# S5 output stage: building the Toeplitz blocks for two half-blocks at a time, with deeper coefficient buffering and a smaller DMA scratch area

A Trainium2 kernel in Tile, reviewed for correctness before it was run.

## The reference

~~~python
import math
import jax, jax.numpy as jnp
from jax import lax
import numpy as np
D_MODEL = 1024
BATCH = 1
SEQ = 1024
DEPTH = 1
PLE_DIM = 256
NORM_EPS = 1e-6
S5_WIDTH = 512
S5_GROUP = 16
S5_GROUPS = S5_WIDTH // S5_GROUP
S5_STATE = 64
S5_DT_MIN = 1e-3
S5_DT_MAX = 1e-1
LRU_WIDTH = 1280
LRU_HEADS = 10
LRU_HEAD_DIM = LRU_WIDTH // LRU_HEADS
LRU_C = 8.0
CONV_WIDTH = 4
IN_SPLITS = (
    S5_WIDTH,
    2 * S5_WIDTH,
    2 * S5_WIDTH + LRU_WIDTH,
    2 * S5_WIDTH + 2 * LRU_WIDTH,
    2 * S5_WIDTH + 2 * LRU_WIDTH + D_MODEL,
)
IN_COLS = 2 * S5_WIDTH + 2 * LRU_WIDTH + 2 * D_MODEL
kernel_name = 'hybrid_s5_rglru_gated_parallel'
def rms_norm(x, g):
    xf = x.astype(jnp.float32)
    y = xf * lax.rsqrt(jnp.mean(xf * xf, axis=-1, keepdims=True) + NORM_EPS)
    return (y * g.astype(jnp.float32)).astype(x.dtype)
def _linear_combine(e1, e2):
    a1, b1 = e1
    a2, b2 = e2
    return (a1 * a2, a2 * b1 + b2)
def s5_ssm(u, a_re, a_im, log_dt, b_re, b_im, c_re, c_im, d_skip):
    f32 = jnp.float32
    bsz, seqlen, _ = u.shape
    uf = u.astype(f32)
    ug = uf.reshape(bsz, seqlen, S5_GROUPS, S5_GROUP)
    lam = lax.complex(a_re.astype(f32), a_im.astype(f32))
    dt = jnp.exp(log_dt.astype(f32))[:, None]
    a_bar = jnp.exp(lam * dt)
    zoh = (a_bar - 1.0) / lam
    b = lax.complex(b_re.astype(f32), b_im.astype(f32))
    b_bar = zoh[..., None] * b
    bu = lax.complex(jnp.einsum('blgc,gnc->lbgn', ug, jnp.real(b_bar)),
                     jnp.einsum('blgc,gnc->lbgn', ug, jnp.imag(b_bar)))
    a_seq = jnp.broadcast_to(a_bar[None, None], (seqlen, 1, S5_GROUPS, S5_STATE))
    _, states = lax.associative_scan(_linear_combine, (a_seq, bu), axis=0)
    y = (jnp.einsum('lbgn,gcn->blgc', jnp.real(states), c_re.astype(f32))
         - jnp.einsum('lbgn,gcn->blgc', jnp.imag(states), c_im.astype(f32)))
    y = y.reshape(bsz, seqlen, S5_WIDTH) + d_skip.astype(f32) * uf
    return y.astype(u.dtype)
def causal_depthwise_conv(x, w, b):
    y = lax.conv_general_dilated(
        x, w[:, None, :].astype(x.dtype), window_strides=(1,),
        padding=[(CONV_WIDTH - 1, 0)],
        dimension_numbers=('NWC', 'WIO', 'NWC'),
        feature_group_count=x.shape[-1])
    return y + b
def rg_lru(x, w_a, b_a, w_x, b_x, lam):
    f32 = jnp.float32
    bsz, seqlen, _ = x.shape
    xf = x.astype(f32)
    xh = xf.reshape(bsz, seqlen, LRU_HEADS, LRU_HEAD_DIM)
    r = jax.nn.sigmoid(jnp.einsum('blhi,hij->blhj', xh, w_a.astype(f32)).reshape(bsz, seqlen, LRU_WIDTH)
                       + b_a.astype(f32))
    i = jax.nn.sigmoid(jnp.einsum('blhi,hij->blhj', xh, w_x.astype(f32)).reshape(bsz, seqlen, LRU_WIDTH)
                       + b_x.astype(f32))
    log_a = -LRU_C * r * jax.nn.softplus(-lam.astype(f32))
    a = jnp.exp(log_a)
    mult = jnp.sqrt(-jnp.expm1(2.0 * log_a))
    _, h = lax.associative_scan(_linear_combine, (a, mult * (i * xf)), axis=1)
    return h.astype(x.dtype)
def setup_inputs(seed: int = 0) -> dict:
    key = jax.random.key(seed)
    ks = jax.random.split(key, 32)
    f32 = jnp.float32
    def nrm(k, shape, scale):
        return jax.random.normal(k, shape, f32) * scale
    L, D, G, N, C, HD = DEPTH, D_MODEL, S5_GROUPS, S5_STATE, S5_GROUP, LRU_HEAD_DIM
    x = nrm(ks[0], (BATCH, SEQ, D), 1.0)
    p = nrm(ks[1], (DEPTH, BATCH, SEQ, PLE_DIM), 1.0)
    g_pre = 1.0 + nrm(ks[2], (L, D), 0.05)
    w_in = nrm(ks[3], (L, D, IN_COLS), D ** -0.5)
    s5_a_re = -0.5 + nrm(ks[4], (L, G, N), 0.01)
    s5_a_im = math.pi * jnp.arange(N, dtype=f32)[None, None, :] + nrm(ks[5], (L, G, N), 0.01)
    s5_log_dt = jax.random.uniform(ks[6], (L, G), f32, math.log(S5_DT_MIN), math.log(S5_DT_MAX))
    s5_b_re = nrm(ks[7], (L, G, N, C), C ** -0.5)
    s5_b_im = nrm(ks[8], (L, G, N, C), C ** -0.5)
    s5_c_re = nrm(ks[9], (L, G, C, N), N ** -0.5)
    s5_c_im = nrm(ks[10], (L, G, C, N), N ** -0.5)
    s5_d = nrm(ks[11], (L, S5_WIDTH), 1.0)
    w_glu = nrm(ks[12], (L, S5_WIDTH, 2 * S5_WIDTH), S5_WIDTH ** -0.5)
    w_bs = nrm(ks[13], (L, S5_WIDTH, D), S5_WIDTH ** -0.5)
    conv_w = nrm(ks[14], (L, CONV_WIDTH, LRU_WIDTH), CONV_WIDTH ** -0.5)
    conv_b = nrm(ks[15], (L, LRU_WIDTH), 0.01)
    lru_w_a = nrm(ks[16], (L, LRU_HEADS, HD, HD), HD ** -0.5)
    lru_b_a = nrm(ks[17], (L, LRU_WIDTH), 0.01)
    lru_w_x = nrm(ks[18], (L, LRU_HEADS, HD, HD), HD ** -0.5)
    lru_b_x = nrm(ks[19], (L, LRU_WIDTH), 0.01)
    a_c = jax.random.uniform(ks[20], (L, LRU_WIDTH), f32, 0.9, 0.999)
    sig = a_c ** (1.0 / LRU_C)
    lru_lambda = jnp.log(sig) - jnp.log1p(-sig)
    w_bl = nrm(ks[21], (L, LRU_WIDTH, D), LRU_WIDTH ** -0.5)
    w_out = nrm(ks[22], (L, D, D), D ** -0.5)
    g_post = 1.0 + nrm(ks[23], (L, D), 0.05)
    w_ple = nrm(ks[24], (L, PLE_DIM, D), PLE_DIM ** -0.5)
    w_ple_gate = nrm(ks[25], (L, D, D), D ** -0.5)
    return {
        'x': x, 'p': p, 'g_pre': g_pre, 'w_in': w_in,
        's5_a_re': s5_a_re, 's5_a_im': s5_a_im, 's5_log_dt': s5_log_dt,
        's5_b_re': s5_b_re, 's5_b_im': s5_b_im, 's5_c_re': s5_c_re, 's5_c_im': s5_c_im,
        's5_d': s5_d, 'w_glu': w_glu, 'w_bs': w_bs,
        'conv_w': conv_w, 'conv_b': conv_b,
        'lru_w_a': lru_w_a, 'lru_b_a': lru_b_a, 'lru_w_x': lru_w_x, 'lru_b_x': lru_b_x,
        'lru_lambda': lru_lambda, 'w_bl': w_bl, 'w_out': w_out, 'g_post': g_post,
        'w_ple': w_ple, 'w_ple_gate': w_ple_gate,
    }
def reference(x, p, g_pre, w_in, s5_a_re, s5_a_im, s5_log_dt, s5_b_re, s5_b_im,
              s5_c_re, s5_c_im, s5_d, w_glu, w_bs, conv_w, conv_b,
              lru_w_a, lru_b_a, lru_w_x, lru_b_x, lru_lambda, w_bl, w_out, g_post,
              w_ple, w_ple_gate):
    for i in range(DEPTH):
        h = rms_norm(x, g_pre[i])
        proj = h @ w_in[i]
        s5_x, s5_g, lru_x, lru_g, gate_s, gate_l = jnp.split(proj, IN_SPLITS, axis=-1)
        y_s = s5_ssm(s5_x, s5_a_re[i], s5_a_im[i], s5_log_dt[i], s5_b_re[i], s5_b_im[i],
                     s5_c_re[i], s5_c_im[i], s5_d[i])
        glu_a, glu_b = jnp.split(jax.nn.gelu(y_s) @ w_glu[i], 2, axis=-1)
        y_s = glu_a * jax.nn.sigmoid(glu_b) * jax.nn.silu(s5_g)
        z_s = y_s @ w_bs[i]
        c = causal_depthwise_conv(lru_x, conv_w[i], conv_b[i])
        y_l = rg_lru(c, lru_w_a[i], lru_b_a[i], lru_w_x[i], lru_b_x[i], lru_lambda[i])
        z_l = (y_l * jax.nn.silu(lru_g)) @ w_bl[i]
        merged = jax.nn.sigmoid(gate_s) * z_s + jax.nn.sigmoid(gate_l) * z_l
        x = x + rms_norm(merged @ w_out[i], g_post[i])
        x = x + (p[i] @ w_ple[i]) * jax.nn.sigmoid(x @ w_ple_gate[i])
    return x
_drawn_inputs = setup_inputs
def setup_inputs(seed=0):
    import zlib
    import numpy as np
    out = dict(_drawn_inputs(seed))
    spreads = {}
    factors = {'s5_a_re': 200.0,
     'lru_b_a': 40.976,
     'lru_b_x': 25.912,
     's5_a_im': 29.096,
     's5_log_dt': 31.104,
     's5_b_re': 40.144,
     's5_b_im': 40.672,
     's5_c_re': 40.568,
     's5_c_im': 39.968}
    for name, (base, spread) in spreads.items():
        noise = np.random.default_rng([zlib.crc32(name.encode()), seed]).standard_normal(out[name].shape)
        drawn = base * np.exp(spread * noise) if base else spread * noise
        out[name] = __import__('jax').numpy.asarray(drawn.astype(out[name].dtype))
    for name, factor in factors.items():
        out[name] = (out[name] * factor).astype(out[name].dtype)
    return out
~~~

## The kernel before

This version passed the check below.

Parts that the change does not touch are left out, as marked.

~~~python
import math
from contextlib import ExitStack
import concourse.bass as bass
import concourse.tile as tile
from concourse import mybir
from concourse._compat import with_exitstack
from concourse.masks import make_identity
F32 = mybir.dt.float32
F32R = mybir.dt.float32r
I32 = mybir.dt.int32
AF = mybir.ActivationFunctionType
ALU = mybir.AluOpType
PSUM = bass.MemoryType.PSUM
DRAM = bass.MemoryType.DRAM
P = 128
NT = 1024
HT = 512
ND = 8
NS = 4
NL = 10
EPS = 1e-6
MAGIC = 12582912.0
# ... lines 23 to 25 left out
TWO_PI = (6.28125, 0.0019340515136718750, 1.2552365660667419e-06, -4.6957524e-10)
CPAR = (("g_pre", 8), ("g_post", 8), ("lam", 10), ("b_a", 10), ("b_x", 10), ("conv_b", 10), ("conv_w", 40))
SPAR = (("a_re", 48), ("a_im", 48), ("log_dt", 48), ("d_skip", 32), ("b", 1024), ("c", 1024))
F_ROWS = (0, 1, 4, 2, 5, 3, 6, 7)
# ... lines 30 to 98 left out
BLOCKS, QUADS = weight_plan()
FIRST = ("O2",)
# ... lines 101 to 108 left out
LAST = chunk_users()
class Weights:
    RING = 6
    RAW = 4
    BY_DMA = ("w_bs", "w_out", "w_ple_gate")
    def __init__(self, ctx, tc, src):
        self.nc = tc.nc
        self.src = src
        self.rawp = ctx.enter_context(tc.tile_pool(name="wraw", bufs=self.RAW))
        self.tmp = ctx.enter_context(tc.tile_pool(name="wtmp", bufs=1))
        self.ring = ctx.enter_context(tc.tile_pool(name="wring", bufs=self.RING))
# ... lines 120 to 128 left out
    def load(self, c):
        if c[1] == 2:
            t = self.tmp.tile([P, 2 * P], F32, tag="rawg", name=f"wraw{self.loads}")
        else:
            t = self.rawp.tile([P, 8 * P], F32, tag="raw", name=f"wraw{self.loads}")
        self.loads += 1
        self.nc.sync.dma_start(t[:, :c[1] * P], self.src[:, c[0] * P:(c[0] + c[1]) * P])
        return t
    def fetch(self, upto):
# ... lines 138 to 148 left out
    def sum(self, upto):
        G = self.nc.gpsimd
        while len(self.ready) <= min(upto, len(QUADS) - 1):
# ... lines 152 to 157 left out
            def add(name, a, b, op, into=None):
                if into is None:
                    s[name] = self.tmp.tile([P, HT], F32, tag=name, name=f"w{name}_{i}")
# ... lines 161 to 167 left out
            if q[0] in FIRST:
                r0, r1 = (self.raws[c] for c in q[1:3])
                s.update(A11=r0[:, :HT], A12=r0[:, HT:], A21=r1[:, :HT], A22=r1[:, HT:])
            if q[0] == "O2":
                self.lows(i)
# ... lines 173 to 179 left out
    def make(self, upto):
        nc = self.nc
        while len(self.done) <= min(upto, len(QUADS) - 1):
# ... lines 183 to 185 left out
            t = self.ring.tile([P, 2, 4, P], F32R, tag="q", name=f"wq{i}")
            hi = t[:, 0].rearrange("p b m -> p (b m)")[:, :n * P]
            lo = t[:, 1].rearrange("p b m -> p (b m)")[:, :n * P]
            nc.scalar.activation(hi, src, AF.Copy)
            q = QUADS[i]
            if q[0] == "plain" and BLOCKS[q[1][0]][0] in self.BY_DMA and i < len(QUADS) - 2 * ND:
                nc.scalar.activation(lo, src, AF.Copy, scale=-1.0)
                nc.gpsimd.dma_start(lo.bitcast(F32), src, accum_op=ALU.add)
            else:
# ... lines 195 to 224 left out
):
    nc = tc.nc
    V, S, G, T = nc.vector, nc.scalar, nc.gpsimd, nc.tensor
    const = ctx.enter_context(tc.tile_pool(name="const", bufs=1))
    dram = ctx.enter_context(tc.tile_pool(name="dram", bufs=1, space=DRAM))
    px = ctx.enter_context(tc.tile_pool(name="px", bufs=2, space=PSUM))
    wide_ctx = ExitStack()
    pw2 = wide_ctx.enter_context(tc.tile_pool(name="pw2", bufs=3, space=PSUM))
    W = Weights(ctx, tc, w)
    pages = ctx.enter_context(tc.tile_pool(name="pages", bufs=1))
    page_pool = {i: pages for i in range(14)}
    def page(i, name, dt=F32R):
        return page_pool[i].tile([P, 2 * NT], dt, tag=f"pg{i}", name=name)
    ple_d = dram.tile([ND, P, NT], F32, name="ple_d")
    sgl_d = dram.tile([ND, P, NT], F32, name="sgl_d")
    sgs_d = dram.tile([ND, P, NT], F32, name="sgs_d")
    sil_d = dram.tile([NS, P, NT], F32, name="sil_d")
    ms_d = dram.tile([ND, P, NT], F32, name="ms_d")
    u_d = dram.tile([NS, 8, 16, 8, P], F32, name="u_d")
    y_d = dram.tile([NS, 8, 8, 16, P], F32, name="y_d")
    pt_d = dram.tile([2, 8, 32 * P], F32, name="pt_d")
    def cst(shape, name, value=None, dt=F32):
        t = const.tile(shape, dt, name=name)
# ... lines 248 to 251 left out
    ones = cst([P, P], "ones", 1.0)
    ident = cst([P, P], "ident")
    make_identity(nc, ident)
    halfpi = cst([P, 1], "halfpi", math.pi / 2)
    cp_t = cst([P, sum(n for _, n in CPAR)], "cp_t")
# ... lines 257 to 265 left out
    HALF = [slice(0, HT), slice(HT, NT)]
    def split(hi, lo, src, eng=None):
        S.activation(hi, src, AF.Copy)
        (eng or V).tensor_tensor(lo, src, hi.bitcast(F32), ALU.subtract)
    def three(ps, wb, xb, start, stop, more=False, xl_last=False):
        (wh, wl), (xh, xl) = wb, xb
        T.matmul(ps, wh, xh, start=start, stop=False, skip_group_check=more)
        for a, b in ((wl, xh), (wh, xl)) if xl_last else ((wh, xl), (wl, xh)):
            T.matmul(ps, a, b, start=False, stop=stop and a is (wh if xl_last else wl), skip_group_check=more)
    def wide(name):
        return pw2.tile([P, NT], F32, tag="pw2", name=name)
    def bank(name):
        return pp.tile([P, HT], F32, tag="pp", name=name)
# ... lines 279 to 299 left out
    def two(nk, rhs, name, pre=lambda k: None, ps=None):
# ... lines 301 to 315 left out
        return ps
    def rows(rhs, name, nk=ND, between=lambda q: False):
        ps = wide(f"ps_{name}")
        k, held = 0, 1
# ... lines 320 to 329 left out
    def tok_rstd(v, ssqs, n, name, res, diag):
        nch = n // P
        ps = px.tile([P, HT], F32, tag="px", name=f"pst_{name}")
# ... lines 333 to 346 left out
        for c in range(nch):
            V.tensor_scalar(diag[:, c, :], ident, r[:, c:c + 1], None, ALU.mult)
        yield
        for h in range(n // HT):
            pb = px.tile([P, HT], F32, tag="px", name=f"psb_{name}_{h}")
            for c in range(4):
                T.matmul(pb[:, c * P:(c + 1) * P], ones, diag[:, 4 * h + c, :], start=True, stop=True)
            res.append(pb)
        yield
# ... lines 356 to 393 left out
    def quarter(t):
        return t.rearrange("p (k n) -> p k n", n=HT)
    tc.swap_default_side()
    edge = ctx.enter_context(tc.tile_pool(name="edge", bufs=1))
    edge.tile([P, 120], F32, name="edge")
    s5x = ExitStack()
    sk = s5x.enter_context(tc.tile_pool(name="sk", bufs=1))
    pctx = ExitStack()
    prob = pctx.enter_context(tc.tile_pool(name="prob", bufs=1))
    pro = pctx.enter_context(tc.tile_pool(name="pro", bufs=1))
    x_half = [pool.tile([P, 4, NT], F32, name=f"xt{i}") for i, pool in enumerate((pro, prob))]
    def xt(k, s=slice(0, NT)):
        return x_half[k // 4][:, k % 4, s]
    def two_rows(i, name, dt=F32):
        return page(i, name, dt).rearrange("p (k n) -> p k n", k=2)
    sdp = two_rows(9, "sdp")
    ssq = sdp[:, 0]
    pf, p_hi, p_lo = two_rows(12, "pf"), two_rows(3, "p_hi", F32R), two_rows(6, "p_lo", F32R)
    sqs = [two_rows(i, f"sqs{i}") for i in (0, 1)]
    ple_sb = [two_rows(i, f"ple_sb{i}") for i in (4, 5, 13, 2)]
    scratch = page(8, "scratch", F32)
    NPAR = sum(n for _, n in SPAR)
    NPT = NPAR - 2048
    pt = scratch[:, :NPT]
    braw = page(7, "braw", F32)
    ET = mybir.EngineType
    ctx.enter_context(tc.manual_schedule(engines={ET.PE, ET.DVE, ET.Activation, ET.Pool}))
    sgn = sk.tile([P, 1], F32, name="sgn")
    bb = sk.tile([P, 512], F32, name="bb")
    d_skip = sk.tile([16, 32], F32, name="d_skip")
    r8 = sk.tile([P, 16], F32, name="r8")
    sinp = sk.tile([P, 160], F32, name="sinp")
    cosp = sk.tile([P, 160], F32, name="cosp")
    pw = sk.tile([P, 2, 9, 32], F32, name="pw")
    toep = sk.tile([P, 4, P], F32, name="toep")
    tq = sk.tile([P, 4, 32], F32, name="tq")
    G.memset(toep, 0.0)
    G.memset(sgn, 1.0)
    G.memset(sgn[64:], -1.0)
    warm = px.tile([P, HT], F32, tag="px", name="warm")
    for _ in range(8):
        T.matmul(warm[:, :P], ones, ones, start=True, stop=True)
    def load_x(ks):
        for k in ks:
            nc.sync.dma_start(xt(k), x[k * P:(k + 1) * P, :])
    W.fetch(0)
    for k in range(2):
        for h in range(2):
            (nc.sync if k or h else nc.scalar).dma_start(pf[:, k, HALF[h]], p[k * P:(k + 1) * P, HALF[h]])
    load_x(range(0, 3))
    W.fetch(1)
    load_x(range(3, 6))
    W.fetch(2)
    load_x(range(6, 8))
    nc.sync.dma_start(cp_t, cpar)
    W.fetch(3)
    nc.sync.dma_start(pt, spar[:, :NPT])
    W.fetch(4)
    def weights(upto):
        W.make(upto)
        W.lows(upto)
# ... lines 455 to 464 left out
    pw_r, pw_i = pw[:, 0], pw[:, 1]
    bb_1 = g32(bb)
    def s5_params():
        used = [NPT]
# ... lines 469 to 541 left out
        for n in (1, 2, 4):
            yield
            br = pw_r[:, n:n + 1, :].to_broadcast([P, n, 32])
            bi = pw_i[:, n:n + 1, :].to_broadcast([P, n, 32])
            ar, ai = pw_r[:, 1:1 + n, :], pw_i[:, 1:1 + n, :]
            dr, di = pw_r[:, 1 + n:1 + 2 * n, :], pw_i[:, 1 + n:1 + 2 * n, :]
# ... lines 548 to 575 left out
        def wide(t, sign):
            if sign:
                s_ = take(32)
                G.tensor_tensor(s_, t, sgn.to_broadcast([P, 32]), ALU.mult)
                t = s_
            return t.unsqueeze(2).to_broadcast([P, 32, 16])
        yield
        pzt = page(3, "pzt", F32)
        pz, pt_ = (pzt[:, 512 * i:512 * i + 512].rearrange("p (r j g) -> p r j g", r=2, j=8) for i in range(2))
        z_r, z_i = (t.unsqueeze(1).to_broadcast([P, 8, 32]) for t in (zr, zi))
        rv, iv = (t[:, 7::-1, :] for t in (pw_r, pw_i))
        def powers_zoh():
# ... lines 588 to 592 left out
            V.tensor_tensor(pz[:, 1], pz[:, 1], pt_[:, 1], ALU.add)
            V.tensor_tensor(pz[:, 1], pz[:, 1], sgn.unsqueeze(2).to_broadcast([P, 8, 32]), ALU.mult)
        turned.extend((powers_zoh, pzt))
        yield
        b1, b2, bt = (g32(braw[:, 512 * j:512 * j + 512]) for j in range(3))
        zrb, zis = wide(zr, False), wide(zi, True)
        G.tensor_tensor(bb_1, b1, zrb, ALU.mult)
        G.tensor_tensor(bt, b2, zis, ALU.mult)
        G.tensor_tensor(bb_1, bb_1, bt, ALU.subtract)
    turned = []
    def turn():
        pzt = turned[1]
        ps = px.tile([P, HT], F32, tag="px", name="pwT")
        for n in range(4):
            T.transpose(ps[:, n * P:(n + 1) * P], pzt[:, n * P:(n + 1) * P], ident)
        pzs = pzt[:, 1024:1536]
        S.activation(pzs, ps, AF.Copy)
        nc.sync.dma_start(pt_d.rearrange("r (h q) (g n) -> (q g) (r h) n", h=2, n=P),
                          pzs.rearrange("p (m n) -> p m n", n=P))
    prep = s5_params()
# ... lines 613 to 630 left out
    stats = tok_rstd(pro.tile([P, 4 * ND], F32, name="rs_pre"), ssqs, NT, "pre", rb, sdp[:, 1])
# ... lines 632 to 635 left out
    def h_hi(k):
        for h in range(2):
            xs = xt(k, HALF[h])
            V.scalar_tensor_tensor(xs, xs, gpre[:, k:k + 1], rb[h], ALU.mult, ALU.mult)
            S.activation(hplain(k, h)[0], xs, AF.Copy)
    def h_lo(k):
        for h in range(2):
# ... lines 643 to 648 left out
    def evict(m):
        sb = ple_sb[m // 2][:, m % 2]
        S.activation(sb, rows_ps[m], AF.Copy)
        nc.sync.dma_start(ple_d[m], sb)
    A, E, Q = square, evict, weights
    plan = {0: ((A, 0), (A, 1)),
# ... lines 655 to 687 left out
    h_hi(1)
    nc.sync.dma_start(braw[:, :1024], spar[:, NPT:NPT + 1024])
    S.activation(d_skip, pt[:16, NPT - 32:], AF.Copy)
    def u_half(m, h, ps, up):
        up = up.rearrange("p (j k) -> p j k", j=8)
        S.activation(up.rearrange("p j k -> p k j"), ps.rearrange("p (k j) -> p k j", j=8), AF.Copy)
        nc.sync.dma_start(u_d[m].rearrange("g c j k -> (g c) j k")[:, :, 64 * h:64 * h + 64], up)
    ups = quarter(page(9, "ups", F32))
    us = [wide(f"ps_u{t}") for t in range(3)]
# ... lines 697 to 716 left out
    for t in range(3):
# ... lines 718 to 723 left out
        for h in range(2):
            up = ups[:, 2 * t + h, :] if t < 2 else pro.tile([P, HT], F32, tag=f"up{h}", name=f"up{h}")
            u_half(t, h, us[t][:, HALF[h]], up)
    pctx.close()
    ev = s5x.enter_context(tc.tile_pool(name="ev", bufs=2))
    wk = s5x.enter_context(tc.tile_pool(name="wk", bufs=1))
    cc = wk.tile([P, 2, 512], F32, tag="cc", name="cc")
    nc.sync.dma_start(cc, spar[:, NPT + 1024:].rearrange("p (r n) -> p r n", r=2))
    c_1, c_2 = (g32(cc[:, i]) for i in range(2))
    cosv = cosp[:, 32:].rearrange("p (m i) -> p m i", m=8)
    sinv = sinp[:, 32:].rearrange("p (m i) -> p m i", m=8)
    s5 = {}
    e_tab = {}
    def s5_ladders():
# ... lines 738 to 742 left out
        for e, m0, steps in ((e1, 1, 4), (e2, 5, 3)):
            V.memset(e[:, 0, :, 0:1], 1.0)
            V.memset(e[:, 1, :, 0:1], 0.0)
            for m in range(steps):
                n = 1 << m
                er, ei = (v[:, m0 + m, :].unsqueeze(1).unsqueeze(3).to_broadcast([P, 2, 16, n]) for v in (cosv, sinv))
                src, dst, t_ = e[:, :, :, 0:n], e[:, :, :, n:2 * n], tm[:, :, :, :n]
                V.tensor_tensor(dst, src, er, ALU.mult)
# ... lines 751 to 755 left out
    def s5_table(hb):
        tt = wk.tile([P, 2, 2, P], F32, tag="tt", name=f"tt{hb}", bufs=2)
        s5["tt", hb] = tt
        sb = wk.tile([P, 2, 2, P], F32, tag="sb", name=f"sb{hb}")
        for i in range(2):
            e1 = e_tab[1][:, :, 2 * hb + i].unsqueeze(2).to_broadcast([P, 2, 8, 16])
            e2 = e_tab[2][:, :, 2 * hb + i]
            for r, t in ((0, tt), (1, sb)):
                V.tensor_tensor(t[:, :, i].rearrange("p r (a b) -> p r a b", b=16),
                                e2[:, r].unsqueeze(1).unsqueeze(3).to_broadcast([P, 2, 8, 16]), e1, ALU.mult)
            yield
        V.tensor_tensor(tt[:, 0], tt[:, 0], sb[:, 1], ALU.subtract)
        V.tensor_tensor(tt[:, 1], tt[:, 1], sb[:, 0], ALU.add)
        yield
    wload = {}
    def s5_load(hb):
        if hb > 7:
            return
        t = page(2 + hb % 2, f"wn{hb}", F32).rearrange("p (s r n) -> p s r n", s=2, r=2)
        for r in range(2):
            nc.sync.dma_start(t[:, 0, r],
                              pt_d[r, :, HT * hb:HT * hb + HT].unsqueeze(0).to_broadcast([16, 8, HT]))
        nc.sync.dma_start(
            t[:, 1].rearrange("p r n -> p (r n)"),
            sbt[:, NT * hb:NT * hb + NT].unsqueeze(1).to_broadcast([16, 8, NT]))
        U = wk.tile([P, 4, P], F32, tag="U", name=f"U{hb}", bufs=2)
        nc.sync.dma_start(U, u_d[hb // 2][4 * (hb % 2):4 * (hb % 2) + 4].rearrange("g c j k -> (c j) g k"))
        wload[hb] = t, U
    def powers(t, hb, sl):
        return t[:, sl, 4 * hb:4 * hb + 4].rearrange("p d g -> p g d").unsqueeze(3)
    def s5_out_weights(hb):
        if hb == 0:
            G.tensor_tensor(cc[:, 0], cc[:, 0], sgn.to_broadcast([P, 512]), ALU.mult)
        ca = wk.tile([P, 4, 9, 16], F32, tag="ca", name=f"ca{hb}", bufs=2)
        s5["ca", hb] = ca
        t9 = wk.tile([P, 576], F32, tag="kt", name=f"t9_{hb}").rearrange("p (g d c) -> p g d c", g=4, d=9)
        pr, pi = (powers(t, hb, slice(0, 9)).to_broadcast([P, 4, 9, 16]) for t in (pw_r, pw_i))
        c1, c2 = (t[:, 4 * hb:4 * hb + 4, :].unsqueeze(2).to_broadcast([P, 4, 9, 16]) for t in (c_1, c_2))
        G.tensor_tensor(ca, pr, c1, ALU.mult)
        G.tensor_tensor(t9, pi, c2, ALU.mult)
        G.tensor_tensor(ca, ca, t9, ALU.subtract)
    def s5_main(hb, table, before):
        b, i0, g0 = hb // 2, 2 * hb, 4 * (hb % 2)
        ta = wk.tile([P, 2, 2, P], F32, tag="ta", name=f"ta{hb}")
        tb = wk.tile([P, 2, 2, P], F32, tag="tb", name=f"tb{hb}")
        tt = s5["tt", hb]
        ca = s5["ca", hb]
        wn, U = wload.pop(hb)
        V.tensor_tensor(wn[:, 0], wn[:, 0], wn[:, 1], ALU.mult)
        win = wn[:, 0, 0].rearrange("p (g n) -> p g n", g=4)
        V.tensor_tensor(wn[:, 0, 0], wn[:, 0, 0], wn[:, 0, 1], ALU.subtract)
        dd = wk.tile([16, 4, 16], F32, tag="dd", name=f"dd{hb}")
        G.tensor_tensor(
            dd, ident[:16, :16].unsqueeze(1).to_broadcast([16, 4, 16]),
            d_skip[:, 4 * hb:4 * hb + 4].unsqueeze(2).to_broadcast([16, 4, 16]), ALU.mult)
        yield
        before()
        s5_load(hb + 1)
        yield
        kt = wk.tile([P, 576], F32, tag="kt", name=f"kt{hb}")[:16, :HT].rearrange("p (g m) -> p g m", g=4)
        ps = px.tile([P, HT], F32, tag="px", name=f"pkt{hb}")
        for g in range(4):
            T.matmul(ps[32 * g:32 * g + 16, :P], bb_1[:, 4 * hb + g, :],
                     ca[:, g, 0:8, :].rearrange("p d c -> p (d c)"), start=True, stop=True, tile_position=(0, 32 * g))
        for g in range(4):
            S.activation(kt[:, g, :], ps[32 * g:32 * g + 16, :P], AF.Copy)
        V.tensor_tensor(kt[:, :, 0:16], kt[:, :, 0:16], dd, ALU.add)
        for j in range(8):
            nc.sync.dma_start(toep[j::8, :, 16 * j:P], kt[:, :, 0:P - 16 * j])
        yield
        pin = px.tile([P, 2, 2, P], F32, tag="px", name=f"pin{hb}")
        for g in range(4):
            T.matmul(pin[:, g // 2, g % 2, :], win[:, g, :], U[:, g, :], start=True, stop=True)
        next(table, None)
        yield
        pq = wk.tile([P, 4, P], F32, tag="pq", name=f"pq{hb}").rearrange("p (r i) n -> p r i n", r=2)
        for g2 in range(2):
            for r in range(2):
                S.activation(pq[64 * g2:64 * g2 + 64, r], pin[64 * r:64 * r + 64, :, g2, :], AF.Copy)
        q = wk.tile([P, 2, 2, P], F32, tag="q", name=f"q{hb}")
        cosb = tt[:, 0].unsqueeze(1).to_broadcast([P, 2, 2, P])
        sinb = tt[:, 1].unsqueeze(1).to_broadcast([P, 2, 2, P])
        V.tensor_tensor(ta, pq, cosb, ALU.mult)
        V.tensor_tensor(tb, pq, sinb, ALU.mult)
        V.tensor_tensor(q[:, 0], ta[:, 0], tb[:, 1], ALU.add)
        V.tensor_tensor(q[:, 1], ta[:, 1], tb[:, 0], ALU.subtract)
        if hb < 7:
            s5_out_weights(hb + 1)
        yield
        for r in range(2):
            for i in range(2):
                V.tensor_tensor_scan(q[:, r, i], r8[:, i0 + i:i0 + i + 1].to_broadcast([P, P]), q[:, r, i], 0.0,
                                     ALU.mult, ALU.add)
        next(table, None)
        e = P - 1
        V.tensor_tensor(ta, q, cosb, ALU.mult)
        V.tensor_tensor(tb, q, sinb, ALU.mult)
        yield
        V.memset(q[:, :, :, 0:1], 0.0)
        for g2 in range(2):
            s = slice(64 * g2, 64 * g2 + 64)
            V.tensor_tensor(q[:64, :, g2, 1:], ta[s, 0, :, :e], tb[s, 1, :, :e], ALU.subtract)
            V.tensor_tensor(q[64:, :, g2, 1:], ta[s, 1, :, :e], tb[s, 0, :, :e], ALU.add)
        next(table, None)
        yield
        def finish():
            for _ in table:
                pass
            ysb = wk.tile([P, 4, P], F32, tag="ysb", name=f"ysb{hb}")
            ps = px.tile([P, HT], F32, tag="px", name=f"py{hb}")
            for g in range(4):
                o_ = ps[:, g * P:(g + 1) * P]
                T.matmul(o_, toep[:, g, :], U[:, g, :], start=True, stop=False)
                T.matmul(o_, ca[:, g, 1:9, :].rearrange("p d c -> p (d c)"), q[:, g // 2, g % 2, :],
                         start=False, stop=True)
            S.activation(ysb.rearrange("p g k -> p (g k)"), ps, AF.Gelu_apprx_tanh)
            for g in range(4):
                nc.sync.dma_start(y_d[b][:, g0 + g], ysb[:, g])
        return finish
    def s5_all():
        for _ in prep:
            yield
        for _ in range(3):
            yield
        yield from s5_ladders()
        turned[0]()
        yield
        yield
        turn()
        yield
        s5_load(0)
        yield from s5_table(0)
        s5_out_weights(0)
        before = lambda: None
        for hb in range(8):
            before = yield from s5_main(hb, s5_table(hb + 1) if hb < 7 else iter(()), before)
        yield
        before()
    def light(wm, dst, silu, tile, **kw):
        ps = rows(hplain, f"L{wm}", **kw)
        t = tile(f"sg_{wm}")
        S.activation(t, ps, AF.Sigmoid)
        if silu:
            V.tensor_tensor(t, t, ps, ALU.mult)
        if dst is not None:
            nc.sync.dma_start(dst, t)
        return t
    def ev_tile(name):
        return ev.tile([P, NT], F32, tag="c", name=name)
    u3 = rows(hplain, "u3")
    def u_last():
        up = ev_tile("up3")
        for h in range(2):
            u_half(3, h, u3[:, HALF[h]], up[:, HALF[h]])
        yield
    bg.append(u_last())
    bg.append(s5_all())
    for m in range(ND):
        light(36 + m, sgl_d[m], False, ev_tile)
    for m in range(ND):
        light(28 + m, sgs_d[m], False, ev_tile)
    for m in range(2):
        light(4 + m, sil_d[m], True, ev_tile)
    drain()
    s5x.close()
    lctx = ExitStack()
    l1 = lctx.enter_context(tc.tile_pool(name="l1", bufs=1))
# ... lines 923 to 937 left out
    def lru_head(m):
        w_ = [conv_w[:, 4 * m + j:4 * m + j + 1] for j in range(4)]
        c = l1.tile([P, NT], F32, tag="c", name=f"c{m}", bufs=2)
        g = l1.tile([P, NT], F32, tag="g", name=f"g{m}", bufs=2)
        r, i, ta, sq = (l1.tile([P, NT], F32, tag=n, name=f"{n}{m}") for n in ("r", "i", "ta", "sq"))
        chl = l1.tile([P, 2, NT], F32R, tag="chl", name=f"chl{m}")
# ... lines 944 to 955 left out
        def gates(h):
            if h == 0:
                held.extend(W.next())
            for t, b, bias in ((r, held[0], b_a), (i, held[1], b_x)):
                ps = px.tile([P, HT], F32, tag="px", name=f"pg{m}{h}")
                three(ps, b, (chl[:, 0, HALF[h]], chl[:, 1, HALF[h]]), True, True)
                S.activation(t[:, HALF[h]], ps, AF.Sigmoid, bias=bias[:, m:m + 1])
            if h == 1:
                bg.append(late())
            return h == 0
        def late():
# ... lines 967 to 977 left out
            t = yrow(m) if m < 8 else l1.tile([P, NT], F32, tag=f"yr{m}", name=f"yr{m}")
# ... lines 979 to 987 left out
        return conv, early, gate, gates
    between = lambda q: False
    for m in range(NL):
        conv, early, gate, gates = lru_head(m)
# ... lines 992 to 996 left out
    def gel_load():
        for i in range(2):
            gel.append(page(10 + i, f"gel{i}", F32).rearrange("p (b n) -> p b n", b=2))
        for b in range(NS):
            nc.sync.dma_start(gel[b // 2][:, b % 2].rearrange("p (j k) -> p j k", j=8),
                              y_d[b].rearrange("j g c k -> (g c) j k"))
    light(6, sil_d[2], True, lambda name: l1.tile([P, NT], F32, tag="c", name=name, bufs=2), between=between)
    sil3 = light(7, None, True, lambda name: l1.tile([P, 2, NT], F32R, tag="chl", name=name).bitcast(F32)[:, 0])
    drain()
    gel_load()
    nc.sync.dma_start(sil_d[3], sil3)
    for m in (8, 9):
        yl[m] = page(m - 4, f"yl{m}").rearrange("p (s n) -> p s n", s=2)
# ... lines 1010 to 1012 left out
    pp = ctx.enter_context(tc.tile_pool(name="pp", bufs=6, space=PSUM))
    rp = ctx.enter_context(tc.tile_pool(name="rp", bufs=1))
    page_pool.update({i: rp for i in (14, 15, 16, 17, 18)})
    h2 = ctx.enter_context(tc.tile_pool(name="h2", bufs=1))
    geo = []
    def gel_build():
        for _ in range(3):
            yield
        for b in range(NS):
            t = page(12 + b, f"geo{b}").rearrange("p (s n) -> p s n", s=2)
            geo.append(t)
            S.activation(t[:, 0], gel[b // 2][:, b % 2], AF.Copy)
            yield
            V.tensor_tensor(t[:, 1], gel[b // 2][:, b % 2], t[:, 0].bitcast(F32), ALU.subtract)
# ... lines 1027 to 1035 left out
    def brow(d, h, gt, ps):
        V.tensor_tensor(gt, gt, ps, ALU.mult)
        nc.sync.dma_start(ms_d[d][:, HALF[h]], gt)
    def b21_ops():
        bop("B21", 0, 1)
# ... lines 1041 to 1047 left out
    xs = [px.tile([P, HT], F32, tag="px", name=f"bX{p}") if p < 2 else bank(f"bX{p}") for p in range(4)]
    gts = []
    for p_ in range(4):
        bprod(xs[p_], "B11", True)
        S.activation(bu[:, p_, :], xs[p_], AF.Copy)
        tick()
        if p_ < 2:
            gts.append(h2.tile([P, NT], F32, tag=f"g{p_}", name=f"bg{p_}"))
            for i in range(2):
                nc.sync.dma_start(gts[p_][:, HALF[i]], sgl_d[4 * p_ + 2 * i][:, HALF[0]])
    for q in range(2):
        W.ahead()
        wb = W.next()
        for i in range(2):
            btail(xs[2 * q + i], wb[2 * i:2 * i + 2], 0, False)
        tick()
    for p_ in range(4):
        bprod(xs[p_], "B21", False)
        brow(2 * p_, 0, gts[p_ // 2][:, HALF[p_ % 2]], xs[p_])
        tick()
# ... lines 1068 to 1084 left out
    for j in range(NS):
        nc.sync.dma_start(ysr(j), sil_d[j])
    et = page(0, "et", F32).rearrange("p (i n) -> p i n", i=2)
    btmp = quarter(page(1, "btmp", F32))
# ... lines 1089 to 1127 left out
    PG = (9, 18, 11, 2, 3, 16, 17, 4, 5, 12, 13, 10, 14, 15, 0, 1, 6, 7, 8)
# ... lines 1129 to 1133 left out
    def sgs_load():
        n = len(gls)
        if n < ND:
            g = gsp[n // 2 % 2][:, n % 2]
            nc.sync.dma_start(g, sgs_d[F_ROWS[n]])
            gls.append(g)
    def bmul(ps, name, held=1):
        W.ahead(held)
        hi, lo = bops[name]
        for k, b in enumerate(W.next()):
            three(ps, b, (hi[:, k, :], lo[:, k, :]), False, k == 3, True)
    for p_ in range(4):
        m, u = 2 * p_, bu[:, p_, :]
        ga = h2.tile([P, NT], F32, tag="g0", name=f"ga{p_}")
        gb = h2.tile([P, NT], F32, tag="g1", name=f"gb{p_}")
        nc.sync.dma_start(ga, sgl_d[m + 1])
        nc.sync.dma_start(gb[:, :HT], sgl_d[m][:, HALF[1]])
        if p_ == 3:
            gsp.extend(page(10 + i, f"gsp{i}", F32).rearrange("p (k n) -> p k n", k=2) for i in range(2))
            for _ in range(4):
                sgs_load()
        z, w_, v = (bank(f"b{n}{p_}") for n in "ZWV")
        bprod(z, "T2", True)
        V.tensor_tensor(z, z, u, ALU.add)
        S.activation(u, z, AF.Copy)
        bprod(w_, "T1", True)
        S.activation(gb[:, HT:], w_, AF.Copy)
        V.tensor_tensor(w_, w_, u, ALU.add)
        tick()
        W.ahead()
        wb = W.next()
        btail(v, wb[2:], 1, True)
        bmul(z, "T3", 2)
        S.activation(u, z, AF.Copy)
        V.tensor_tensor(v, v, gb[:, HT:], ALU.add)
        V.tensor_tensor(v, v, u, ALU.add)
        brow(m + 1, 1, ga[:, HALF[1]], v)
        tick()
        btail(w_, wb[:2], 1, False)
        bmul(w_, "B22", 2)
        brow(m, 1, gb[:, :HT], w_)
        tick()
        btail(z, wb[2:], 0, False)
        bmul(z, "T4")
        brow(m + 1, 0, ga[:, HALF[0]], z)
# ... lines 1179 to 1192 left out
    def lagged(lo, src, hi):
        S.activation(hi, src, AF.Copy)
        late.append((lo, src, hi))
        flush(1)
# ... lines 1197 to 1220 left out
    def ms_load(n):
        if n < ND:
            msr[n] = h2.tile([P, NT], F32, tag=f"g{n % 2}", name=f"msr{n}")
            nc.sync.dma_start(msr[n], ms_d[F_ROWS[n]])
    def t_row(k):
        yield
# ... lines 1227 to 1269 left out
    def last_op():
# ... lines 1271 to 1278 left out
        for k in range(ND):
            nc.sync.dma_start(x1p[k // 2][:, k % 2], x[k * P:(k + 1) * P, :])
    mix = {1: [None] * 2, 0: [None] * 2}
    sq, ssq = ([t[:, HALF[i]] for i in range(2)] for t in (
        h2.tile([P, NT], F32, tag=f"g{j}", name=n) for j, n in enumerate(("sq", "ssq"))))
# ... lines 1284 to 1314 left out
    for p_ in range(4):
        def keep():
            S.activation(mixt(2 * p_, 1), xs[p_], AF.Copy)
            if p_ > 1:
                S.activation(mixt(2 * p_, 0), xs[p_], AF.Copy)
        product(xs[p_], "B11", True, keep)
    bg.append(b22_ops())
    for p_ in range(2):
        product(xs[p_], "B21", False)
        S.activation(mixt(2 * p_, 0), xs[p_], AF.Copy)
        square(0, xs[p_])
    add_square(0)
    for p_ in range(4):
        u, c21, c22 = mixt(2 * p_, 1), mixt(2 * p_ + 1, 0), mixt(2 * p_ + 1, 1)
        ps = bank(f"oY{p_}")
        product(ps, "T2", True)
        V.tensor_tensor(u, u, ps, ALU.add)
        if p_ == 3:
            bg.append(last_op())
        ps = bank(f"oZ{p_}")
        product(ps, "T3", True)
        V.tensor_tensor(c21, u, ps, ALU.add)
        ps = bank(f"oW{p_}")
        product(ps, "T1", True)
        V.tensor_tensor(c22, c21, ps, ALU.add)
        V.tensor_tensor(u, u, ps, ALU.add)
        square(1, c22)
        ps = bank(f"oV{p_}")
        product(ps, "B22", True)
        V.tensor_tensor(u, u, ps, ALU.add)
        square(1, u)
# ... lines 1346 to 1348 left out
    def post_half(h):
# ... lines 1350 to 1353 left out
        add_square(h)
        st = tok_rstd(dg[:, 2, 32 * h:32 * h + 32], [ssq[h]], HT, f"post{h}", out_, dg[:, h, :])
        if h == 0:
            yield
# ... lines 1358 to 1372 left out
    def gate_half(h, hl):
# ... lines 1374 to 1385 left out
        for m in range(ND):
            pl = plp[:, m % 4, :]
            nc.sync.dma_start(pl, ple_d[m][:, HALF[h]])
            sb = sbp[:, m % 4, :]
            def finish(ps, cs):
                S.activation(sb[:, cs], ps, AF.Sigmoid)
                V.tensor_tensor(sb[:, cs], sb[:, cs], pl[:, cs], ALU.mult)
                V.tensor_tensor(sb[:, cs], sb[:, cs], x1(m, h)[:, cs], ALU.add)
                nc.sync.dma_start(out[m * P:(m + 1) * P, h * HT + cs.start:h * HT + cs.stop], sb[:, cs])
            if h or m < ND - 1:
                finish(first.get(m) or plain(ND, rhs, f"pg{h}{m}", (h,))[h], slice(0, HT))
                continue
            W.ahead()
            wq = [W.next(), W.next()]
            for c in range(2):
                ps = bank(f"ps_pgz{c}")[:, :HT // 2]
                cs = slice(c * HT // 2, (c + 1) * HT // 2)
                for k in range(ND):
                    three(ps, wq[k // 4][k % 4], [v[:, cs] for v in rhs(k, h)], k == 0, k == ND - 1)
                if c == 0:
                    finish(ps, cs)
                    continue
                cut = [slice(HT // 2, HT // 2 + P), slice(HT // 2 + P, HT)]
                for i, q in enumerate(cut):
                    S.activation(sb[:, q], ps[:, i * P:(i + 1) * P], AF.Sigmoid)
                for q in cut:
                    V.tensor_tensor(sb[:, q], sb[:, q], pl[:, q], ALU.mult)
                    V.tensor_tensor(sb[:, q], sb[:, q], x1(m, h)[:, q], ALU.add)
                nc.sync.dma_start(out[m * P:(m + 1) * P, h * HT + cs.start:h * HT + cs.stop], sb[:, cs])
    dg = quarter(page(PG[1], "diags", F32))
    bg.append(post_half(1))
    for name, row in (("T4", 1), ("T4", 3), ("T4", 5), ("T4", 7), ("B21", 4), ("B21", 6)):
        c, ps = mixt(row, 0), bank(f"oV{row}")
        product(ps, name, True)
        V.tensor_tensor(c, c, ps, ALU.add)
        squares[0].append(c)
# ... lines 1422 to 1427 left out
def kernel(**inputs):
    import numpy as np
    import concourse.bacc as bacc
    from concourse.bass_utils import run_bass_kernel_spmd
    a = {n: np.asarray(v) for n, v in inputs.items()}
# ... lines 1433 to 1440 left out
    def states(v):
        return np.concatenate([np.tile(v.T, (2, 1)), v.reshape(16, P).T], axis=1)
# ... lines 1443 to 1447 left out
    v = {
        "g_pre": cols(a["g_pre"][0]),
        "g_post": cols(a["g_post"][0]),
        "lam": cols(a["lru_lambda"][0]),
        "b_a": cols(a["lru_b_a"][0]),
        "b_x": cols(a["lru_b_x"][0]),
        "conv_b": cols(a["conv_b"][0]),
        "conv_w": a["conv_w"][0].reshape(4, NL, P).transpose(2, 1, 0).reshape(P, NL * 4),
        "a_re": states(a["s5_a_re"][0]),
        "a_im": states(a["s5_a_im"][0]),
        "log_dt": states(np.repeat(a["s5_log_dt"][0][:, None], 64, axis=1)),
        "d_skip": np.tile(a["s5_d"][0].reshape(32, 16).T, (8, 1)),
        "b": stacked(a["s5_b_re"][0], a["s5_b_im"][0]),
        "c": stacked(*(a["s5_c_" + r][0].transpose(0, 2, 1) for r in ("re", "im"))),
    }
    arrays = {
        "x_t": a["x"][0].T,
        "p_t": a["p"][0, 0].T,
        "w_blocks": np.concatenate(blocks, axis=1),
        "cpar": np.concatenate([v[n] for n, _ in CPAR], axis=1),
        "spar": np.concatenate([v[n] for n, _ in SPAR], axis=1),
        "sbt": np.stack([
            np.concatenate([a["s5_b_re"][0], a["s5_b_im"][0]], axis=1),
            np.concatenate([a["s5_b_im"][0], a["s5_b_re"][0]], axis=1),
        ]).reshape(2, 8, 4, P, 16).transpose(4, 1, 0, 2, 3).reshape(16, 2 * 32 * P),
    }
    arrays = {n: np.ascontiguousarray(t) for n, t in arrays.items()}
    nc = bacc.Bacc("TRN2", target_bir_lowering=False, num_devices=1)
    aps = [
        nc.dram_tensor(n, t.shape, mybir.dt.from_np(t.dtype), kind="ExternalInput").ap()
        for n, t in arrays.items()
    ]
    aps.append(nc.dram_tensor("out_t", (NT, NT), F32, kind="ExternalOutput").ap())
    with tile.TileContext(nc) as tc:
        tile_hybrid_trunk(tc, *aps)
    r = run_bass_kernel_spmd(nc, [arrays], core_ids=[0])
    return np.ascontiguousarray(r.results[0]["out_t"].T)[None]
~~~

## The change

The Toeplitz matrices of the S5 scan were built once per half-block: four small matmuls, four copies, one add and eight small DMAs. The change builds them for two half-blocks on every even `hb`, so that the eight scatter DMAs and the skip-term add run four times instead of eight. To feed this, `s5_out_weights` runs two half-blocks ahead with three `ca` buffers, and `toep`, `kt` and `dd` hold eight groups. The extra SBUF comes from halving the dynamic DMA scratch to 8192 bytes.

~~~diff
--- before.py
+++ after.py
@@ -424,9 +424,9 @@
     r8 = sk.tile([P, 16], F32, name="r8")
     sinp = sk.tile([P, 160], F32, name="sinp")
     cosp = sk.tile([P, 160], F32, name="cosp")
     pw = sk.tile([P, 2, 9, 32], F32, name="pw")
-    toep = sk.tile([P, 4, P], F32, name="toep")
+    toep = sk.tile([P, 8, P], F32, name="toep")
     tq = sk.tile([P, 4, 32], F32, name="tq")
     G.memset(toep, 0.0)
     G.memset(sgn, 1.0)
     G.memset(sgn[64:], -1.0)
@@ -785,11 +785,11 @@
         return t[:, sl, 4 * hb:4 * hb + 4].rearrange("p d g -> p g d").unsqueeze(3)
     def s5_out_weights(hb):
         if hb == 0:
             G.tensor_tensor(cc[:, 0], cc[:, 0], sgn.to_broadcast([P, 512]), ALU.mult)
-        ca = wk.tile([P, 4, 9, 16], F32, tag="ca", name=f"ca{hb}", bufs=2)
+        ca = wk.tile([P, 4, 9, 16], F32, tag="ca", name=f"ca{hb}", bufs=3)
         s5["ca", hb] = ca
-        t9 = wk.tile([P, 576], F32, tag="kt", name=f"t9_{hb}").rearrange("p (g d c) -> p g d c", g=4, d=9)
+        t9 = wk.tile([P, 1024], F32, tag="kt", name=f"t9_{hb}")[:, :576].rearrange("p (g d c) -> p g d c", g=4, d=9)
         pr, pi = (powers(t, hb, slice(0, 9)).to_broadcast([P, 4, 9, 16]) for t in (pw_r, pw_i))
         c1, c2 = (t[:, 4 * hb:4 * hb + 4, :].unsqueeze(2).to_broadcast([P, 4, 9, 16]) for t in (c_1, c_2))
         G.tensor_tensor(ca, pr, c1, ALU.mult)
         G.tensor_tensor(t9, pi, c2, ALU.mult)
@@ -803,26 +803,31 @@
         wn, U = wload.pop(hb)
         V.tensor_tensor(wn[:, 0], wn[:, 0], wn[:, 1], ALU.mult)
         win = wn[:, 0, 0].rearrange("p (g n) -> p g n", g=4)
         V.tensor_tensor(wn[:, 0, 0], wn[:, 0, 0], wn[:, 0, 1], ALU.subtract)
-        dd = wk.tile([16, 4, 16], F32, tag="dd", name=f"dd{hb}")
-        G.tensor_tensor(
-            dd, ident[:16, :16].unsqueeze(1).to_broadcast([16, 4, 16]),
-            d_skip[:, 4 * hb:4 * hb + 4].unsqueeze(2).to_broadcast([16, 4, 16]), ALU.mult)
+        if hb % 2 == 0:
+            dd = wk.tile([16, 8, 16], F32, tag="dd", name=f"dd{hb}")
+            G.tensor_tensor(
+                dd, ident[:16, :16].unsqueeze(1).to_broadcast([16, 8, 16]),
+                d_skip[:, 4 * hb:4 * hb + 8].unsqueeze(2).to_broadcast([16, 8, 16]), ALU.mult)
         yield
         before()
         s5_load(hb + 1)
         yield
-        kt = wk.tile([P, 576], F32, tag="kt", name=f"kt{hb}")[:16, :HT].rearrange("p (g m) -> p g m", g=4)
-        ps = px.tile([P, HT], F32, tag="px", name=f"pkt{hb}")
-        for g in range(4):
-            T.matmul(ps[32 * g:32 * g + 16, :P], bb_1[:, 4 * hb + g, :],
-                     ca[:, g, 0:8, :].rearrange("p d c -> p (d c)"), start=True, stop=True, tile_position=(0, 32 * g))
-        for g in range(4):
-            S.activation(kt[:, g, :], ps[32 * g:32 * g + 16, :P], AF.Copy)
-        V.tensor_tensor(kt[:, :, 0:16], kt[:, :, 0:16], dd, ALU.add)
-        for j in range(8):
-            nc.sync.dma_start(toep[j::8, :, 16 * j:P], kt[:, :, 0:P - 16 * j])
+        if hb % 2 == 0:
+            kt = wk.tile([P, 1024], F32, tag="kt", name=f"kt{hb}")[:16].rearrange("p (n m) -> p n m", n=8)
+            ps = px.tile([P, HT], F32, tag="px", name=f"pkt{hb}")
+            for g in range(4):
+                for b_ in range(2):
+                    T.matmul(ps[32 * g:32 * g + 16, b_ * P:(b_ + 1) * P], bb_1[:, 4 * (hb + b_) + g, :],
+                             s5["ca", hb + b_][:, g, 0:8, :].rearrange("p d c -> p (d c)"), start=True, stop=True,
+                             tile_position=(0, 32 * g))
+            for g in range(4):
+                S.activation(kt.rearrange("p (b g) m -> p g b m", b=2)[:, g],
+                             ps[32 * g:32 * g + 16, :2 * P].rearrange("p (b m) -> p b m", b=2), AF.Copy)
+            V.tensor_tensor(kt[:, :, 0:16], kt[:, :, 0:16], dd, ALU.add)
+            for j in range(8):
+                nc.sync.dma_start(toep[j::8, :, 16 * j:P], kt[:, :, 0:P - 16 * j])
         yield
         pin = px.tile([P, 2, 2, P], F32, tag="px", name=f"pin{hb}")
         for g in range(4):
             T.matmul(pin[:, g // 2, g % 2, :], win[:, g, :], U[:, g, :], start=True, stop=True)
@@ -838,10 +843,10 @@
         V.tensor_tensor(ta, pq, cosb, ALU.mult)
         V.tensor_tensor(tb, pq, sinb, ALU.mult)
         V.tensor_tensor(q[:, 0], ta[:, 0], tb[:, 1], ALU.add)
         V.tensor_tensor(q[:, 1], ta[:, 1], tb[:, 0], ALU.subtract)
-        if hb < 7:
-            s5_out_weights(hb + 1)
+        if hb < 6:
+            s5_out_weights(hb + 2)
         yield
         for r in range(2):
             for i in range(2):
                 V.tensor_tensor_scan(q[:, r, i], r8[:, i0 + i:i0 + i + 1].to_broadcast([P, P]), q[:, r, i], 0.0,
@@ -864,9 +869,9 @@
             ysb = wk.tile([P, 4, P], F32, tag="ysb", name=f"ysb{hb}")
             ps = px.tile([P, HT], F32, tag="px", name=f"py{hb}")
             for g in range(4):
                 o_ = ps[:, g * P:(g + 1) * P]
-                T.matmul(o_, toep[:, g, :], U[:, g, :], start=True, stop=False)
+                T.matmul(o_, toep[:, 4 * (hb % 2) + g, :], U[:, g, :], start=True, stop=False)
                 T.matmul(o_, ca[:, g, 1:9, :].rearrange("p d c -> p (d c)"), q[:, g // 2, g % 2, :],
                          start=False, stop=True)
             S.activation(ysb.rearrange("p g k -> p (g k)"), ps, AF.Gelu_apprx_tanh)
             for g in range(4):
@@ -885,8 +890,9 @@
         yield
         s5_load(0)
         yield from s5_table(0)
         s5_out_weights(0)
+        s5_out_weights(1)
         before = lambda: None
         for hb in range(8):
             before = yield from s5_main(hb, s5_table(hb + 1) if hb < 7 else iter(()), before)
         yield
@@ -1471,9 +1477,9 @@
             np.concatenate([a["s5_b_im"][0], a["s5_b_re"][0]], axis=1),
         ]).reshape(2, 8, 4, P, 16).transpose(4, 1, 0, 2, 3).reshape(16, 2 * 32 * P),
     }
     arrays = {n: np.ascontiguousarray(t) for n, t in arrays.items()}
-    nc = bacc.Bacc("TRN2", target_bir_lowering=False, num_devices=1)
+    nc = bacc.Bacc("TRN2", target_bir_lowering=False, num_devices=1, dynamic_dma_scratch_size=8192)
     aps = [
         nc.dram_tensor(n, t.shape, mybir.dt.from_np(t.dtype), kind="ExternalInput").ap()
         for n, t in arrays.items()
     ]
~~~

## The check

The check is the build for the chip, then a run in the instruction-level simulator with its race detector on. The run must end, and the outputs must be finite and agree with the reference within bounds. The ways it can end:

A. it passes
B. a data race: two accesses to the same memory (SBUF, PSUM or DRAM) that nothing orders, a PSUM bank conflict among them
C. a semaphore race: a wait that different increments can meet, or an increment or clear that is not ordered with a wait and can change what the wait sees
D. deadlock or hang: instructions wait on each other for ever, whether the build finds the cycle, the simulator stops, or the run times out
E. NaN or inf turns up in an output or on the way
F. wrong values: finite, but they differ from the reference by more than the check allows
G. a read of memory that was never written or still holds another tile's data, or an access out of bounds
H. the build refuses the kernel: no space, an operand or instruction that the hardware rules do not allow, or a check of the builder such as low-precision accumulation
I. the chip stops the program with an error

## The review, before the run

**`toep` reuse across pairs (highest risk).** It is rewritten only in stage 2 of even `hb`. Its readers are the `finish` matmuls on `toep[:, 4 * (hb % 2) + g, :]`.
- `finish(0)` runs from `before()` in stage 1 of `s5_main(1)`, and `finish(1)` in stage 1 of `s5_main(2)`. The next writes come in stage 2 of `s5_main(2)`, so both readers precede them in program order.
- The same holds for pairs 2/3, 4/5 and 6/7. `finish(7)` follows the loop.
- It is one tile, so Tile orders the DMA writes after the PE reads.
- Zeros: `G.memset(toep, 0.0)` covers the enlarged tile. DMA `j` writes only columns from `16 * j`, so the triangle below stays zero.

**`ca` lookahead.** The pair build reads `s5["ca", hb + b_]`.
- For `hb=0`, `s5_out_weights(0)` and `(1)` have run. For even `hb≥2`, `ca{hb}` comes from main(hb-2) and `ca{hb+1}` from main(hb-1). `if hb < 6` ends at `ca7`.
- When `ca{hb+2}` is first written in main(hb), `ca{hb}` and `ca{hb+1}` are live. `ca{hb-1}` had its last read in `finish(hb-1)`, stage 1 of the same trip. Three live tiles fit `bufs=3`, so there is no slot cycle.
- The sign flip of `cc[:, 0]` still happens only for `hb == 0`, before both initial calls use it.

**Tag `kt`, one slot.** The first-write order is t9_0, t9_1, kt0, t9_2, t9_3, kt2, and so on. Each tile's last use precedes the next first write in program order. t9_2 on Pool waits for the eight DMAs that read kt0. These depend on earlier work only, so Pool may stall but no cycle forms.

**Layout.** `kt` index n is `b*4 + g`, from `"p (b g) m -> p g b m"`.
- PSUM columns are `b*128 + m`, so both sides of the copy are [16, 2, 128].
- `dd` uses `d_skip[:, 4 * hb:4 * hb + 8]`, group `4*hb + n`. The last slice is 24:32 of 32 columns.
- `bb_1` reaches index 31 at most. `toep` slot `4*(hb%2)+g` matches n.
- All 16×1024 elements of `kt` are written by the four copies before the add and the DMAs read them.

**PSUM `pkt`.** Two matmuls with `start=True, stop=True` now share a quadrant and bank in different columns. The PSUM page of the Trainium skill says a first matmul clears the written bits of the bank and quadrants but not the data. Nothing accumulates afterwards, so the first result survives. `pin` already uses this pattern. The tile takes 256 of 512 columns. The ACT copies depend on the matmuls, and odd trips allocate one `px` tile fewer.

**`dd`.** Pool writes it in stage 0 of even trips, and DVE reads it in stage 2 of the same trip. The next write is two trips later. Safe.

**SBUF space.** Growth per partition:
- `toep`: 2048 bytes
- third `ca`: 2304 bytes
- `kt`: (1024−576)·4 = 1792 bytes
- `dd`: 256 bytes

The total is 6400 bytes. The SBUF page gives the scratch as 16 KiB, so halving it frees 8192. The prologue phase (`sk`, `prob`, `pro`) grows only by the `toep` share.

**Smaller scratch (least trusted).** The SWDGE user shown is `nc.gpsimd.dma_start(lo.bitcast(F32), src, accum_op=ALU.add)`, at most [128, 512] fp32. By the DMA page's accounting for a 128-partition transfer, that is about nine descriptors per engine and side. At 16 bytes each, 8 KiB holds 512 per ring. The six-slot weight ring bounds the transfers in flight, so about 54 descriptors are live. Even several-fold splitting fits. The `toep` DMAs go through `nc.sync` and do not use this ring. What remains is whether the builder accepts the size.

**Numerics.** The products, signs and add order are the same as before, only regrouped. No new dtype appears.

Chances: A 0.87, B 0.02, C 0.01, D 0.03, E 0.005, F 0.02, G 0.01, H 0.03, I 0.005.

Forecast: A

## The result

The version passed the check. It also gave the right result on a Trainium2 chip.

## Which parts matter

Each of these was run through the same check:

- the change without its part at lines 789 to 791 (from `ca = wk.tile([P, 4, 9, 16], F32, tag="ca", name=f"ca{hb}", bufs=2)`) of the kernel before: passed the check
- the change without its part at lines 807 to 824 (from `dd = wk.tile([16, 4, 16], F32, tag="dd", name=f"dd{hb}")`) of the kernel before: was refused by the build ("AssertionError: in_.size() = 8192, out.size() = 16384 in_.shape = (16, 4, 128), out.shape = (16, 8, 128) /   line 327, in rows: tick() /   line 282, in tick: if next(g, bg) is bg:")
- the change without its part at lines 868 to 868 (from `T.matmul(o_, toep[:, g, :], U[:, g, :], start=True, stop=False)`) of the kernel before: gave wrong values ("output 0 (1, 1024, 1024): relative error 3.092e-01 (under 2e-2 is asked for); farthest at (0, 2, 845): -0.7209910154342651 for 2.7570879459381104")

## Why

**`toep` between pairs.** Even trips write all eight slots in stage 2, through `nc.sync.dma_start(toep[j::8, :, 16 * j:P], kt[:, :, 0:P - 16 * j])`. Odd trips write nothing there. The readers are the `finish` matmuls, which `before()` runs one trip later in stage 1 (for `finish(7)`, after the loop).

For the first pair, `finish(0)` runs in stage 1 of `s5_main(1)` and `finish(1)` in stage 1 of `s5_main(2)`. The next writes come in stage 2 of `s5_main(2)`, so both readers precede them in code order. `toep` is one tile, so Tile makes the DMAs wait for those reads. Had `before()` stood after the pair build, `finish(1)` would have multiplied by the next pair's blocks (not run).

**The slot index.** `finish` reads `toep[:, 4 * (hb % 2) + g, :]`, and the second half-block of a pair lies in slots 4 to 7. The run that kept `toep[:, g, :]` here gave wrong values: "output 0 (1, 1024, 1024): relative error 3.092e-01 (under 2e-2 is asked for)". There every odd `hb` used the even neighbour's matrix. This shows that the index is needed and that the check sees a wrong Toeplitz block.

**Sizes that belong together.** With the old per-trip build left in place, the build refused the kernel: "in_.shape = (16, 4, 128), out.shape = (16, 8, 128)". The scatter takes all slots of `toep`, so `kt` must carry eight groups too. Its order is `b*4 + g`, from `"p (b g) m -> p g b m"`. That matches the `dd` slice `4 * hb:4 * hb + 8` and the read index in `finish`. An order of `(g b)` would have kept the shapes legal and mixed up the blocks (not run).

**The lookahead.** The pair build reads `ca{hb}` and `ca{hb+1}`. The calls `s5_out_weights(0)` and `s5_out_weights(1)` start the chain, and `s5_out_weights(hb + 2)` under `if hb < 6` ends it at `ca7`. With the old bound of 7, the trip `hb = 6` would have asked for groups 32 to 35 of 32 (not run).

**`ca` slots.** Three slots cover the live set: when `ca2` is first written in `s5_main(0)`, `ca0` and `ca1` are still needed. The run without this part kept `bufs=2` and the 576-wide `t9`, and it passed. So the third slot is not what makes the kernel correct.

With two slots, the waiter is the Pool write of `ca2`, in `s5_main(0)`. The holder is `ca0`, whose last read is `finish(0)`, later in code order in `s5_main(1)`. In the lines shown, `finish(0)` needs `toep`, `U`, `q` and `ca0`, none of which comes from Pool work after `ca2`. These lines show no cycle, and the run shows that the wait ends; the weight work that shares the engine queues is partly left out and was not traced. The narrower `t9` does no harm, because slots of one tag take the size of the largest tile and `kt` asks for 1024.

**`kt`, one slot.** The first-write order is t9_0, t9_1, kt0, t9_2, t9_3, kt2. Each tile's last use precedes the next first write in code order.

**PSUM.** Two `start=True, stop=True` matmuls share a bank and a quadrant in different columns. According to the PSUM page of the Trainium skill, the second clears written-bits and not data. Nothing accumulates into `pkt` afterwards, so the first result stands.

**Not settled.** No run isolates the 8192-byte scratch, so it is not shown whether the added 6400 bytes per partition needed it or how much of the ring is used. The effect on speed is not shown.

## On a chip

The chip run gave the right result, so the halved scratch held for this kernel's Pool-queue DMAs in that run. The debugging page of the Trainium skill lists too many descriptors for the Pool queue's carveout as a cause of hangs. Nothing shown says whether the simulator models that limit, so its pass alone would have left the scratch size open.

## The review in hindsight

The forecast was right. The deciding step was placing `finish(0)` and `finish(1)` before the stage-2 writes of `s5_main(2)`, together with checking that "`toep` slot `4*(hb%2)+g` matches n". The run with the old index confirmed that this match carries the values.

One inference was right but rested on more than the kernel needed: "Three live tiles fit `bufs=3`, so there is no slot cycle." The run with two slots passed as well, so the absence of a cycle does not rest on the third slot. Following what `finish(0)` needs from Pool would have pointed to this in the code shown, as far as the left-out lines allow.

The descriptor estimate for the smaller scratch was rough. The check and the chip run passed with that size, but no run measured the ring's use.

## What to carry to other kernels

When a build step is batched over two trips, follow its index through the producer's layout, the buffer and every consumer. Here one consumer left at the old index built and ran but gave wrong values, while a producer left at the old shape was refused by the build. When lookahead grows, count the live tiles against the slots, and where the slots are too few, check whether the holder's release depends, directly or through any engine's queue, on the waiter or on work queued behind it, which would be a deadlock. Two slots passed here.
